# A change to a kernel

A Trainium2 kernel in raw Bass. Each change is traced through the code before it is run; then its result is given, and at the end why.

## The inputs

From the reference program:

~~~python
D_MODEL = 1024
BATCH = 1
SEQ = 1024
DEPTH = 1
N_META = 16
CHUNK = 128
Q_BLOCK = 128
PAD = CHUNK - N_META
D_SSD = 2 * D_MODEL
SSD_HEAD_DIM = 64
H_SSD = D_SSD // SSD_HEAD_DIM
SSD_GROUPS = 4
D_STATE = 128
CONV_K = 4
CONV_DIM = D_SSD + 2 * SSD_GROUPS * D_STATE
H_ATT = 16
ATT_HEAD_DIM = 64
D_ATT = H_ATT * ATT_HEAD_DIM
N_COLS = D_SSD + CONV_DIM + H_SSD + D_ATT + 3 * D_ATT + H_ATT + 2 * D_MODEL
EPS = 1e-6
PLE_DIM = 256
HEAD_DIM = 64
DIFF_HEADS = 4
DIFF_QK = 2 * HEAD_DIM
DIFF_V = 2 * HEAD_DIM
DIFF_WIDTH = DIFF_HEADS * DIFF_V
DIL_HEADS = 8
DIL_WIDTH = DIL_HEADS * HEAD_DIM
DIL_PATTERNS = ((128, 1), (512, 4), (2048, 16))
MIX_WIDTH = DIFF_WIDTH + DIL_WIDTH
NORM_EPS = 1e-6
MASK_VALUE = -1e30
IN_SPLIT_SIZES = (
    DIFF_HEADS * DIFF_QK,
    DIFF_HEADS * DIFF_QK,
    DIFF_WIDTH,
    DIL_WIDTH,
    DIL_WIDTH,
    DIL_WIDTH,
    MIX_WIDTH,
)
IN_WIDTH = sum(IN_SPLIT_SIZES)
_drawn_inputs = setup_inputs
def setup_inputs(seed=0):
    out = dict(first_inputs(seed))
    for name, value in second_inputs(seed + 1).items():
        if name != "x":
            out[name + "_2"] = value
    return out
def setup_inputs(seed=0):
    import zlib
    import numpy as np
    out = dict(_drawn_inputs(seed))
    spreads = {}
    factors = {'mix_norm_g_2': 6.635,
     'diff_q_norm_g_2': 8.0,
     'diff_k_norm_g_2': 8.0,
     'lambda_q1_2': 6.07,
     'lambda_k1_2': 4.399,
     'lambda_k2_2': 3.909,
     'diff_sub_norm_g_2': 8.0,
     'dil_q_norm_g_2': 8.0,
     'dil_k_norm_g_2': 8.0,
     'ple_norm_g_2': 8.0}
    for name, (base, spread) in spreads.items():
        noise = np.random.default_rng([zlib.crc32(name.encode()), seed]).standard_normal(out[name].shape)
        drawn = base * np.exp(spread * noise) if base else spread * noise
        out[name] = __import__('jax').numpy.asarray(drawn.astype(out[name].dtype))
    for name, factor in factors.items():
        out[name] = (out[name] * factor).astype(out[name].dtype)
    return out
~~~

## The kernel

This version passes the check below. Parts that the changes do not touch are left out, as marked.

~~~python
import concourse.bass as bass
from concourse import mybir
from contextlib import ExitStack
import math
F32 = mybir.dt.float32
F32R = mybir.dt.float32r
BF16 = mybir.dt.bfloat16
ALU = mybir.AluOpType
ACT = mybir.ActivationFunctionType
P = 128
D = 1024
T = 1024
META = 16
L = META + T
KT = D // P
# ... lines 16 to 21 left out
THIRDS = [(0, 348), (348, 696), (696, 1040)]
EARLY = 4
HALVES = [(META, META + 512), (META + 512, L)]
# ... lines 25 to 55 left out
def gemm_k(nc, out, w_hi, w_lo, a_hi, a_lo, k, kk=KT, first=True, final=True):
    nc.tensor.matmul(out, w_hi[:, k], a_hi, start=(k == 0 and first), stop=False)
    nc.tensor.matmul(out, w_hi[:, k], a_lo, start=False, stop=False)
    return nc.tensor.matmul(out, w_lo[:, k], a_hi, start=False, stop=(k == kk - 1 and final))
def gemm(nc, out, w_hi, w_lo, a_hi, a_lo, kk=KT):
    for k in range(kk):
        last = gemm_k(nc, out, w_hi, w_lo, a_hi(k), a_lo(k), k, kk)
# ... lines 63 to 66 left out
class Weights:
    def __init__(self, nc, ctx, src):
        self.nc, self.src, self.base = nc, src, -2
        self.raw = ctx.enter_context(nc.sbuf_tensor("w_raw", [P, 2, KT, P], F32))
        self.hi = ctx.enter_context(nc.sbuf_tensor("w_hi", [P, 2, KT, P], F32R))
        self.lo = ctx.enter_context(nc.sbuf_tensor("w_lo", [P, 2, KT, P], F32R))
        s = lambda n: ctx.enter_context(nc.semaphore("w_" + n))
        self.loaded = [s("loaded0"), s("loaded1")]
# ... lines 75 to 78 left out
        self.used = s("used")
# ... lines 80 to 82 left out
    def load(self, eng, i, per, n, row=None):
        m = i * per + (self.base + n + 2)
        eng.wait_ge(self.raw_free, m + 1)
        src = self.src[bass.ds(m if row is None else row, 1)].rearrange("a p k -> (a p) k")
        eng.dma_start(self.raw[:, n % 2].rearrange("p k n -> p (k n)"), src).then_inc(self.loaded[n % 2], 16)
    def split(self, eng, i, per, n):
        m = i * per + (self.base + n + 2)
        r = n % 2
        eng.wait_ge(self.loaded[r], i * (8 * per) + 8 * (self.base + n - r + 2) + 16)
        eng.wait_ge(self.used, m + 1)
        eng.sem_inc(self.turns, 1)
        self.nc.gpsimd.tensor_scalar(self.hi[:, r], self.raw[:, r], 1.0, 1.0, ALU.mult, ALU.mult).then_inc(self.hi_done, 1)
        eng.wait_ge(self.hi_done, m + 1)
        self.nc.gpsimd.tensor_tensor(self.lo[:, r], self.raw[:, r], self.hi[:, r].bitcast(F32),
                                     ALU.subtract).then_inc(self.ready, 1)
        eng.wait_ge(self.ready, m + 1)
        eng.sem_inc(self.raw_free, 1)
# ... lines 100 to 104 left out
def lead_phase(nc, K, xT, gain, u_hi, u_lo):
    NCH = CH + 1
    with ExitStack() as ctx:
# ... lines 108 to 114 left out
        turned, copied, squared, rooted, inverted, diag_ok, spread, scaled, hi_ok, lo_ok = (s(n) for n in
            ["turned", "copied", "squared", "rooted", "inverted", "diag", "spread", "scaled", "hi", "lo"])
        block = ctx.enter_context(nc.Block())
        ps = K.psum
# ... lines 119 to 221 left out
def ssd_phase(nc, K, u_hi, u_lo, sm):
    NCH, NP = CH + 1, 6 * 3
    with ExitStack() as ctx:
        sb = lambda n, sh, dt=F32: ctx.enter_context(nc.sbuf_tensor(n, sh, dt))
        W = K.W
# ... lines 227 to 230 left out
        feats = sb("conv_out", [P, 6, L])
# ... lines 232 to 235 left out
        sq = sb("squares", [P, 2, T])
# ... lines 237 to 244 left out
        y_ok, st_ok = s("y"), s("states")
        xdt_ok, cb_ok, seg_ok, m_ok = s("xdt"), s("cb"), s("seg"), s("m")
# ... lines 247 to 253 stand in the diff
        B = {n: tok(i, SM) for i, n in enumerate(["raw", "v", "e", "w", "l", "q", "t", "sp"])}
        adt, alast = tok(8, SSD_H), zf[:, NCH * SM * 8 + NCH * SSD_H:NCH * SM * 8 + 2 * NCH * SSD_H].rearrange("p (c n) -> p c n", c=NCH)
        row = lambda t, i: t[:, :, :, :].rearrange("p s h l -> p (s h l)")[0:SM, L * i:L * i + L]
        rows, ncT, eh, el = row(seg, 0), row(seg, 1), row(cd, 0), row(cd, 1)
        onesL = sq[:, :, :].rearrange("p a t -> p (a t)")[0:SM, 0:L]
        F = slice(SSD_H, SM)
        whi, wlo = sb("wdf_hi", [P, KT, SM], F32R), sb("wdf_lo", [P, KT, SM], F32R)
# ... lines 261 to 267 stand in the diff
            ["adt", "cum_mm", "combined", "back_mm", "back", "diff", "small"])
        fill_mm, fill_ok, fill_st = s("gate_mm"), s("gate_copied"), s("gate_stored")
        nc_ok, eh_ok, el_ok, acs_out, st = d("nc"), d("ech_hi"), d("ech_lo"), d("acs_out"), d("stored")
        block = ctx.enter_context(nc.Block())
        ps = K.psum
        bank = lambda n, w=512: ps[:, 512 * n:512 * n + w]
# ... lines 274 to 276 left out
        def groups(eng, one):
            for g in range(GROUPS):
# ... lines 279 to 286 stand in the diff
            for g in range(GROUPS):
                for n in range(10):
                    W.load(sp, g, 10, n)
                    if g == 0 and n == 5:
                        sp.wait_ge(back_ok, 2)
                        sp.dma_start(K.s["acs"], rows[0:SSD_H, META:L]).then_inc(acs_out, 16)
# ... lines 293 to 299 left out
            for i in range(EARLY):
                W.load(sp, GROUPS - 1, 10, 10 + i)
            sp.wait_ge(stored, 64 * GROUPS + 16)
# ... lines 303 to 309 stand in the diff
            W.split(pool, 0, 0, -1)
            for g in range(GROUPS):
                for n in range(6):
                    W.split(pool, g, 10, n)
                if g == 0:
                    pool.wait_ge(sm_ok, 1)
                for c in range(8):
                    Lc = META if c == 0 else P
# ... lines 318 to 322 left out
                    if c % 2 == 1:
                        W.split(pool, g, 10, 6 + c // 2)
            for i in range(EARLY - 2):
# ... lines 326 to 334 stand in the diff
                    if t >= 1:
                        pe.wait_ge(raw_ok, g * NP + 3 * t + j - 2)
                    if (g, t, j) == (0, 5, 2):
# ... lines 338 to 346 stand in the diff
                pe.wait_ge(w_split, 1)
                for j, (a, b) in enumerate(THIRDS):
                    gemm(nc, ps[0:SM, 512 * (3 + j):512 * (3 + j) + b - a], whi, wlo,
                         lambda k: u_hi[:, k, a:b], lambda k: u_lo[:, k, a:b]).then_inc(rows_mm, 1)
# ... lines 351 to 371 left out
            def one(g, more):
                for t in range(1, 6):
# ... lines 374 to 378 left out
                    if g == 0 and t == 4:
# ... lines 380 to 386 stand in the diff
                    if c >= 1:
                        pe.wait_ge(xdt_ok, g * 9 + c)
                    for f in range(4):
                        last = nc.tensor.transpose(ps[0:n, 1024 + P * f:1024 + P * f + P], feats[:, f, a:b], K.ident[:, :])
# ... lines 391 to 393 left out
                    if c >= 2:
                        pe.wait_ge(cb_ok, g * 8 + c - 1)
                    if c <= 7:
                        last = nc.tensor.transpose(ps[0:n, 1536:1536 + P], feats[:, 4, a:b], K.ident[:, :])
# ... lines 398 to 402 left out
                def zunit(u):
# ... lines 404 to 411 left out
                    gemm(nc, bank(0), W.hi[:, t % 2], W.lo[:, t % 2],
                         lambda k: u_hi[:, k, a:b], lambda k: u_lo[:, k, a:b]).then_inc(zproj, 1)
# ... lines 414 to 454 left out
                if more:
# ... lines 456 to 470 stand in the diff
        def _(act):
            act.sem_inc(rooted, 2)
# ... lines 473 to 477 left out
            def take(g, t):
                act.wait_ge(conv_ok, g * 6 + t + 1)
                for j, (a, b) in enumerate(THIRDS):
                    act.wait_ge(proj_ok, g * NP + 3 * t + j + 1)
                    if j == 2:
                        act.sem_inc(W.used, 1)
                    src = bank(6 + j if (g, t) == (0, 0) and j < 2 else 3 * (t % 2) + j, b - a)
                    nc.scalar.activation(raw[:, t % 2, 3 + a:3 + b], src, ACT.Copy).then_inc(raw_ok, 1)
            def one(g, more):
                def silu(t):
                    act.wait_ge(conv_ok, g * 6 + t + 3)
                    nc.scalar.activation(feats[:, t], feats[:, t], ACT.Silu).then_inc(silu_ok, 1)
# ... lines 490 to 509 left out
                for t in range(1, 6):
# ... lines 511 to 524 left out
                    elif t == 4:
                        act.wait_ge(back_mm, 1)
                        nc.scalar.activation(rows[:, META:L], ps[0:SM, 3072:4096], ACT.Copy).then_inc(back_ok, 1)
                        nc.scalar.activation(rows[:, 0:META], ps[0:SM, 512 * 5 + 400:512 * 5 + 400 + META], ACT.Copy).then_inc(back_ok, 1)
# ... lines 529 to 554 left out
                    nc.scalar.activation(z[:, f], z[:, f], ACT.Silu).then_inc(zsilu, 1)
                for f in range(4):
# ... lines 557 to 565 stand in the diff
                        if h == 1:
                            act.sem_inc(W.used, 1)
                        nc.scalar.activation(z[:, i, 512 * h:512 * h + 512], bank(2 * i + h), ACT.Copy).then_inc(fill_ok, 1)
                    act.wait_ge(fill_ok, 2 * i + 2)
# ... lines 570 to 576 stand in the diff
                if not more:
                    early_gate(1)
# ... lines 579 to 585 stand in the diff
            for j, (a, b) in enumerate(THIRDS):
                act.wait_ge(rows_mm, j + 1)
# ... lines 588 to 590 left out
        def _(dve):
# ... lines 592 to 595 left out
            sc = Chain(dve, dchn)
            def softplus():
                raw_, v, e, w, l, q, t, sp = (B[n] for n in ("raw", "v", "e", "w", "l", "q", "t", "sp"))
                dve.wait_ge(K.kept, 16 * KT)
                sc.link(nc.vector.memset(raw_, 0.0))
# ... lines 601 to 607 stand in the diff
                dve.wait_ge(exped, 1)
                ts(w, e, 1.0, None, ALU.add).then_inc(one_ok, 1)
                dve.wait_ge(one_ok, 1)
                sc.link(ts(t, w, -1.0, 1e-30, ALU.add, ALU.max))
# ... lines 612 to 617 left out
                sc.link(tt(t, t, q, ALU.add))
# ... lines 619 to 649 left out
            for g in range(GROUPS):
# ... lines 651 to 686 left out
                def decay_c(d):
# ... lines 688 to 690 left out
                    tt(cd[:, d % 3], cd[:, d % 3], feats[:, 5, a:b].unsqueeze(1).to_broadcast([P, HG, P]), ALU.mult).then_inc(cd_ok, 1)
                def mask(d):
                    dve.wait_ge(bturn, g * 9 + d + 1)
                    tt(cb[:, d % 2], ps[:, 1664:1664 + P], K.tri[:, :], ALU.mult).then_inc(cb_ok, 1)
                    dve.wait_ge(cb_ok, g * 8 + d)
                    dve.wait_ge(exp_ok, g * 8 + d)
                    tt(seg[:, d % 3], seg[:, d % 3], cb[:, d % 2].unsqueeze(1).to_broadcast([P, HG, P]), ALU.mult).then_inc(m_ok, 1)
                def carry(c):
# ... lines 699 to 704 left out
                        dve.wait_ge(y_ok, g * 8 + c - 1)
                    ch.link(tt(heads(state[:, c % 2]), heads(state[:, (c - 1) % 2]),
# ... lines 707 to 712 stand in the diff
                    for f in range(4):
                        last = stt(feats[:, f, a:b], feats[:, f, a:b], par[:, g, 30 + f:31 + f],
                                   ps[:, 512 * y_bank(c) + P * f:512 * y_bank(c) + P * (f + 1)], ALU.mult, ALU.add)
# ... lines 716 to 743 left out
                skip(8)
                dve.wait_ge(y1_ok, g * 8 + 8)
# ... lines 746 to 751 stand in the diff
                for f in range(4):
                    stt(feats[:, f, META:L], feats[:, f, META:L], par[:, g, 34 + f:35 + f], rms[:, :], ALU.mult, ALU.mult).then_inc(yf_ok, 1)
                dve.wait_ge(yf_ok, g * 4 + 4)
                assert ch.n == ch.per, ch.n
def ssd_out_phase(nc, K, u_hi, u_lo, res, late):
    NY = 16
    with ExitStack() as ctx:
        sb = lambda n, sh, dt=F32: ctx.enter_context(nc.sbuf_tensor(n, sh, dt))
        W = K.W
        yraw = sb("yo_raw", [P, NY, 512])
# ... lines 762 to 764 left out
        hi_ok, lo_ok, done, copied, stored = s("hi"), s("lo"), s("done"), s("copied"), K.pssd_st
# ... lines 766 to 768 left out
        ps = K.psum
# ... lines 770 to 772 left out
        def _(sp):
            for h in range(2):
                for k in range(NY):
                    W.load(sp, h, NY, k)
            sp.wait_ge(gate_st, 32)
        @block.gpsimd
        def _(pool):
# ... lines 780 to 786 stand in the diff
            W.wait(pe, 0, NY, -1)
            for h, (a, b) in enumerate(HALVES):
                gemm(nc, gate_bank(1, h), W.hi[:, 1], W.lo[:, 1], lambda k: u_hi[:, k, a:b], lambda k: u_lo[:, k, a:b]).then_inc(gate_mm, 1)
            for h in range(2):
                for f in range(8):
                    pe.wait_ge(copied, h * 8 + f + 1)
                    for p in range(2):
                        W.wait(pe, h, NY, 2 * f + p)
                        for k in range(KT):
                            if f == 0:
                                pe.wait_ge(lo_ok, h * NY + 8 * p + k + 1)
# ... lines 798 to 801 left out
        def _(act):
# ... lines 803 to 807 left out
            def split(h, k):
                act.wait_ge(y_in[k // 4], 16 * h + 16)
                nc.scalar.activation(y_hi[:, k], yraw[:, k], ACT.Copy).then_inc(hi_ok, 1)
            def release(n):
                act.wait_ge(done, n + 1)
                act.sem_inc(W.used, 1)
# ... lines 814 to 865 left out
def fox_phase(nc, K, u_hi, u_lo, fm):
# ... lines 867 to 897 left out
    with ExitStack() as ctx:
        sb = lambda n, sh, dt=F32: ctx.enter_context(nc.sbuf_tensor(n, sh, dt))
        W = K.W
# ... lines 901 to 919 left out
        stored = [s("stored0"), s("stored1")]
        carried, cleared = s("carried"), s("cleared")
        block = ctx.enter_context(nc.Block())
        ps = K.psum
# ... lines 924 to 933 left out
        def _(sp):
            def lines(g, r):
                for j in range(2):
                    src = nc_src[g, j:j + 1] if isinstance(g, int) else nc_src[bass.ds(g, 1), j]
                    sp.dma_start(ncb[:, j], src.to_broadcast([P, L])).then_inc(nc_in, 16)
# ... lines 939 to 947 left out
            def section(i, q):
# ... lines 949 to 952 left out
                for n in range(2, 4):
                    W.load(sp, i, 8, 4 + 4 * q + n)
# ... lines 955 to 958 left out
            for r in range(2):
                sp.wait_ge(K.pssd_st[r], 16 * 8)
# ... lines 961 to 966 stand in the diff
        def passes(one):
# ... lines 968 to 1226 left out
        def _(dve):
            def low(p, r, u):
                a, b = cols[u]
                dve.wait_ge(proj_act, index(p, u) + 1)
                hi, lo = ((q_hi, q_lo) if tile[u] == 0 else (k_hi, k_lo))
# ... lines 1232 to 1316 left out
def merge_phase(nc, K, u_hi, u_lo, fm, h_hi, h_lo):
    with ExitStack() as ctx:
        sb = lambda n, sh, dt=F32: ctx.enter_context(nc.sbuf_tensor(n, sh, dt))
        W = K.W
# ... lines 1321 to 1327 left out
        b_in, unit, sig_ok, g1_ok, g2_ok, gm, m_ok = s("bin"), s("unit"), s("sig"), s("g1"), s("g2"), s("gm"), s("m")
        stored = [s("stored0"), s("stored1")]
# ... lines 1330 to 1334 left out
        FULL = KT - EARLY // 2
        units_to = lambda f: 6 * min(f, FULL) + 2 * max(f - FULL, 0)
        out_bank = lambda f: 0 if f == KT - 1 else 2048
        block = ctx.enter_context(nc.Block())
        ps = K.psum
        def store(act, f):
            act.wait_ge(m_ok, f + 1)
            act.dma_start(K.s["merged"][f], pssd[:, f % 2]).then_inc(stored[f % 2], 16)
            if f + 2 < KT:
                act.wait_ge(stored[f % 2], 16 * (f // 2 + 1))
                act.dma_start(pssd[:, f % 2], K.s["pssd"][f + 2]).then_inc(p_in[f % 2], 16)
        @block.sync
        def _(sp):
            sp.dma_start(bias[:, :], K.d["gate_bias"]).then_inc(b_in, 16)
            for n in range(3 * KT - EARLY):
                W.load(sp, 0, 0, n)
# ... lines 1351 to 1359 stand in the diff
            for f in range(KT):
                for n in range(3) if f < FULL else [2]:
# ... lines 1362 to 1372 left out
                    for h in range(2):
                        if n < 2:
                            act_hi = lambda k: u_hi[:, k, META + 512 * h:META + 512 * (h + 1)]
                            act_lo = lambda k: u_lo[:, k, META + 512 * h:META + 512 * (h + 1)]
# ... lines 1377 to 1380 left out
                        gemm(nc, ps[:, o:o + 512], wh, wl, act_hi, act_lo).then_inc(unit, 1)
            for u in range(2):
                W.wait(pe, 0, 0, 3 * KT - EARLY + u)
# ... lines 1384 to 1390 stand in the diff
                nc.scalar.activation(h_hi[:, k, 0:512], head(k), ACT.Copy).then_inc(mh_ok, 1)
# ... lines 1392 to 1408 left out
            for f in range(KT):
                for n in range(2):
                    for h in range(2):
                        if f < FULL:
                            act.wait_ge(unit, 6 * f + 2 * n + h + 1)
                            if h == 1:
                                act.sem_inc(W.used, 1)
# ... lines 1416 to 1423 left out
                if f == KT - 2:
# ... lines 1425 to 1428 left out
                    act.wait_ge(unit, 6 * FULL - 2)
# ... lines 1430 to 1435 left out
                    high(7)
# ... lines 1437 to 1442 stand in the diff
        def _(dve):
# ... lines 1444 to 1455 left out
            def low(k):
                dve.wait_ge(mh_ok, k + 1)
                nc.vector.tensor_tensor(h_lo[:, k, 0:512], head(k), h_hi[:, k, 0:512].bitcast(F32), ALU.subtract).then_inc(ml_ok, 1)
            for f in range(KT):
# ... lines 1460 to 1467 left out
                for h in range(2):
                    c = slice(512 * h, 512 * (h + 1))
                    dve.wait_ge(unit, units_to(f + 1) - 1 + h)
# ... lines 1471 to 1480 left out
def post_phase(nc, K, a_hi, a_lo, o1, x1, row_of):
    UNITS = 2 * KT
# ... lines 1483 to 1487 left out
    with ExitStack() as ctx:
        sb = lambda n, sh, dt=F32: ctx.enter_context(nc.sbuf_tensor("o_" + n, sh, dt))
        W = K.W
        raw, o0, x0 = sb("raw", [P, KT, 512]), sb("first", [P, KT, 512]), sb("x", [P, KT, 512])
        sq, sqx, un, rs = sb("sq", [P, 2, 512]), sb("sqx", [P, 4, 512]), sb("un", [P, 2, 512]), sb("rs", [P, 512])
# ... lines 1493 to 1497 left out
        hi_ok, lo_ok, unit, copied, squared, summed = (s(n) for n in ["hi", "lo", "unit", "copied", "squared", "summed"])
        rooted, inverted, scaled, added, sqx_ok, sumx = (s(n) for n in ["rooted", "inverted", "scaled", "added", "sqx", "sumx"])
        un_ok, h_hi, h_lo, kept = s("un"), s("h_hi"), s("h_lo"), s("kept")
        block = ctx.enter_context(nc.Block())
        ps = K.psum
        bank = lambda n: ps[:, 512 * n:512 * n + 512]
        OUT, SUM0, SUMX, SUM1 = 6, 2, 3, 0
# ... lines 1505 to 1512 stand in the diff
            for k in range(KT):
                sp.dma_start(raw[:, k], K.s["merged"][k][:, SECOND]).then_inc(m_in[k], 16)
            for n in range(2, 4):
                W.load(sp, 0, 0, n, row_of(n + 2))
            for k in range(KT):
                sp.dma_start(x1(k), K.s["xT"][k][:, SECOND]).then_inc(x1_in, 16)
            for n in range(4, UNITS):
                W.load(sp, 0, 0, n, row_of(n + 2))
# ... lines 1521 to 1531 stand in the diff
            def total(u):
                pe.wait_ge(squared, u + 1)
                nc.tensor.matmul(bank(SUM1 if u // KT else SUM0), K.ones[:, :], sq[:, u % 2], start=(u % KT == 0), stop=(u % KT == KT - 1)).then_inc(summed, 1)
            def total_x(k):
                pe.wait_ge(sqx_ok, k + 1)
                nc.tensor.matmul(bank(SUMX), K.ones[:, :], sqx[:, k % 4], start=(k == 0), stop=(k == KT - 1)).then_inc(sumx, 1)
            pe.sem_inc(unit, 2)
            for u in range(2, UNITS):
# ... lines 1540 to 1549 left out
                last.then_inc(unit, 1)
# ... lines 1551 to 1558 left out
        def _(act):
# ... lines 1560 to 1562 left out
            def root(n, src):
                nc.scalar.activation(rs[:, :], src, ACT.Sqrt, scale=1.0 / D, bias=K.eps[:, 0:1]).then_inc(rooted, 1)
            for u in range(UNITS):
# ... lines 1566 to 1574 left out
                for k in squares_in.get(u, []):
                    act.wait_ge(added, k + 1)
                    least(act, sumx, k - 3)
                    nc.scalar.activation(sqx[:, k % 4], x0[:, k], ACT.Square).then_inc(sqx_ok, 1)
                if u == 13:
                    act.wait_ge(sumx, KT)
                    root(1, bank(SUMX))
                for k in highs_in.get(u, []):
# ... lines 1583 to 1589 stand in the diff
                nc.scalar.activation(o1(f) if u // KT else o0[:, f], bank(OUT + u % 2), ACT.Identity, scale=gain_o[:, f:f + 1]).then_inc(copied, 1)
        @block.vector
        def _(dve):
# ... lines 1593 to 1596 left out
            def invert(n):
                dve.wait_ge(rooted, n + 1)
                nc.vector.reciprocal(rs[:, :], rs[:, :]).then_inc(inverted, 1)
                dve.wait_ge(inverted, n + 1)
            def split(k):
                dve.wait_ge(h_hi, k + 1)
                tt(a_lo[:, k, FIRST], un[:, k % 2], a_hi[:, k, FIRST].bitcast(F32), ALU.subtract).then_inc(h_lo, 1)
# ... lines 1604 to 1629 left out
def mixers_phase(nc, K, u_hi, u_lo, strips, pt, S, o1, x1, row_of):
    PASSES, DIFF, U, SPAN = 8, 4, 16, 2 * T - P
# ... lines 1632 to 1684 left out
    with ExitStack() as ctx:
        sb = lambda n, sh, dt=F32: ctx.enter_context(nc.sbuf_tensor("a_" + n, sh, dt))
        W = K.W
# ... lines 1688 to 1691 left out
        sq, un = sb("sq", [P, 2, 512]), sb("un", [P, 2, 512])
# ... lines 1693 to 1700 left out
        gfull, gfree, sfull, sfree = s("proj_full"), s("proj_free"), s("small_full"), s("small_free")
        sq_ok, rs_ok, rs_c, un_ok, hi_ok, lo_ok = s("squared"), s("rs"), s("rs_chain"), s("scaled"), s("hi"), s("lo")
# ... lines 1703 to 1707 left out
        stored = [s(f"stored{i}") for i in range(3)]
# ... lines 1709 to 1711 left out
        ps = K.psum
# ... lines 1713 to 1746 left out
        def _(sp):
# ... lines 1748 to 1757 left out
            def store(p, h):
                n = 2 * p + h
                sp.wait_ge(y_ok, n + 1)
                sp.dma_start(K.s["mix"][p][:, 512 * h:512 * h + 512], zT[:, n % 3]).then_inc(stored[n % 3], 16)
            def load(n):
                W.load(sp, 0, 0, n, row_of(n + 2))
            def keep(ks):
# ... lines 1765 to 1772 stand in the diff
            load(3)
            keep(range(3, KT))
            for n in range(4, 9):
                load(n)
            for p in range(PASSES):
                q = p + 1
                if p == LAST:
                    sp.wait_ge(gfull, 8 * PASSES)
# ... lines 1781 to 1791 left out
                if p == LAST:
                    for k in range(LAST):
# ... lines 1794 to 1797 left out
                        sp.wait_ge(stored[2 * k % 3], 16 * (2 * k // 3) + 16)
                        sp.dma_start(mixed(k), K.s["mix"][k][:, 0:512]).then_inc(mix_in[k % 2], 16)
                if q < PASSES:
                    load(4 * q + 6)
                    load(4 * q + 7)
# ... lines 1803 to 1808 stand in the diff
        @block.gpsimd
        def _(pool):
            def split_rows(q, g):
                c = number_of(q, g)
                if g in (GK0, GK1):
                    at = slice(512 * g, 512 * g + 512)
                    hi, lo = k_hi[:, q % 2, at], k_lo[:, q % 2, at]
                    least(pool, st_ok, 16 * (q - 1))
                else:
                    n = 2 * q + g - GQ0
                    hi, lo = q_hi[:, n % 3], q_lo[:, n % 3]
                    least(pool, st_ok, 16 * (q - 1) + (8 if g == GQ1 else 0))
                pool.wait_ge(un_ok, c + 1)
                nc.gpsimd.tensor_copy(hi, un[:, c % 2]).then_inc(hi_ok, 1)
                pool.wait_ge(hi_ok, c + 1)
                nc.gpsimd.tensor_tensor(lo, un[:, c % 2], hi.bitcast(F32), ALU.subtract).then_inc(lo_ok, 1)
            opening = {1: 0, 2: 1, 3: 2, 4: 3, 5: 4, 7: 5, 9: 6}
            for p in range(-1, PASSES):
                q = p + 1
                for x in range(U):
                    if q < PASSES and x in normed_at(q):
                        split_rows(q, normed_at(q)[x])
                    if p < 0:
                        if x in opening:
                            W.split(pool, 0, 0, opening[x])
                    elif x == 0:
                        W.split(pool, 0, 0, 4 * p + 7)
                    elif x in (4, 8, 12) and q < PASSES:
                        W.split(pool, 0, 0, 4 * q + 3 + x // 4)
            pool.wait_ge(w_got, 16)
            pw4 = pw.rearrange("p (b c) -> p b c", b=4)
# ... lines 1840 to 1845 stand in the diff
                n = 8 * q + place(q, g)
                a = 512 * (g % 2)
                if k == 0:
                    least(pe, gfree, n - 1)
                    if q == 0 or g % 2 == 0:
                        W.wait(pe, 0, 0, tile_of(q, g))
                if n == KT // 2:
                    pe.wait_ge(lox_ok, k + 1)
                w = tile_of(q, g) % 2
                last = gemm_k(nc, gbank(n), W.hi[:, w], W.lo[:, w], u_hi[:, k, a:a + 512], u_lo[:, k, a:a + 512], k)
                if k == KT - 1:
                    last.then_inc(gfull, 1)
            def extra(it):
# ... lines 1859 to 1866 left out
                if kind == "S":
                    pe.wait_ge(sq_ok, number_of(q, g) + 1)
# ... lines 1869 to 1952 left out
            for p in range(-1, PASSES):
                q = p + 1
                for x in range(U):
                    X = nexts(p, x)
# ... lines 1957 to 1967 left out
                    for n, (g, k) in enumerate(gemms):
# ... lines 1969 to 1972 left out
                        for j in totals_x.get((x, n + 1), []) if p < 0 else []:
                            pe.wait_ge(sqx_ok, j + 1)
                            nc.tensor.matmul(ps[:, 512:1024], K.ones[:, :], sqx(j), start=(j == 0), stop=(j == KT - 1)).then_inc(sumx, 1)
# ... lines 1976 to 1991 left out
            for u in range(2):
                W.wait(pe, 0, 0, 36 + u)
# ... lines 1994 to 2000 stand in the diff
                n = 8 * q + place(q, g)
                act.wait_ge(gfull, n + 1)
                if ends_tile(q, g):
                    act.sem_inc(W.used, 1)
                if g <= GQ1:
                    c = number_of(q, g)
                    least(act, un_ok, c - 1)
                    nc.scalar.activation(sq[:, c % 2], gbank(n), ACT.Square).then_inc(sq_ok, 1)
# ... lines 2009 to 2131 left out
            for p in range(-1, PASSES):
                q = p + 1
                for x in range(U):
                    X = nexts(p, x)
# ... lines 2136 to 2173 left out
            serve(("D", PASSES - 1, 1))
            for n in range(13, 2 * KT):
# ... lines 2176 to 2181 stand in the diff
            def low_p(k):
                for h in range(2):
                    dve.wait_ge(p_hi_ok, 2 * k + h + 1)
                    tt(p_lo(k, h), ps[:, GB + 512 * h:GB + 512 * h + 512], p_hi(k, h).bitcast(F32), ALU.subtract).then_inc(p_lo_ok, 1)
            def low_mix(k):
                dve.wait_ge(mix_hi, k + 1)
                tt(u_lo[:, k, 0:512], mixed(k), u_hi[:, k, 0:512].bitcast(F32), ALU.subtract).then_inc(mix_lo, 1)
            def add(X):
# ... lines 2190 to 2196 left out
                tt(pt[:, X % 3], ps[:, score_bank(X):score_bank(X) + 1024].rearrange("p (j c) -> p j c", j=2), strip, ALU.add).then_inc(add_ok, 1)
            def scale(q, g):
# ... lines 2199 to 2204 left out
                stt(un[:, c % 2], un[:, c % 2], gain, sq[:, c % 2], ALU.mult, ALU.mult).then_inc(rs_c, 1)
                dve.wait_ge(step_ok, roots[it] + 1)
                dve.wait_ge(rs_c, c + 1)
                stt(un[:, c % 2], ms(it), 1.5, un[:, c % 2], ALU.add, ALU.mult).then_inc(un_ok, 1)
# ... lines 2209 to 2316 left out
            for p in range(-1, PASSES):
                q = p + 1
                for x in range(U):
                    X = nexts(p, x)
# ... lines 2321 to 2353 left out
def tail_phase(nc, K, xr, a_hi, a_lo):
    UNITS = 2 * KT
    roots_of = {1: [0, 1], 2: [2, 3], 3: [4, 5], 4: [6, 7]}
    half_of = lambda u: slice(512 * (u // KT), 512 * (u // KT) + 512)
    with ExitStack() as ctx:
        sb = lambda n, sh, dt=F32: ctx.enter_context(nc.sbuf_tensor("t_" + n, sh, dt))
        W = K.W
        raw = sb("raw", [P, KT, 512])
        sq, un, rs = sb("sq", [P, 2, 512]), sb("un", [P, 2, 512]), sb("rs", [P, 512])
# ... lines 2363 to 2367 left out
        hi_ok, lo_ok, unit, added, squared, summed = (s(n) for n in ["hi", "lo", "unit", "added", "squared", "summed"])
        rooted, inverted, scaled, r_hi, r_lo = (s(n) for n in ["rooted", "inverted", "scaled", "r_hi", "r_lo"])
        gate_mm, sig_ok, prod_ok, sum_ok, turned, copied = (s(n) for n in
            ["gate_mm", "sig", "prod", "sum", "turned", "copied"])
        stored = [s(f"stored{i}") for i in range(4)]
        block = ctx.enter_context(nc.Block())
        ps = K.psum
        GAIN = K.gains[:, 3 * KT:4 * KT]
        bank = lambda n: ps[:, 512 * n:512 * n + 512]
# ... lines 2377 to 2379 left out
        row_of = lambda c: W.row + c % KT + KT * (c // UNITS)
        @block.sync
        def _(sp):
# ... lines 2383 to 2387 left out
                    sp.dma_start(xr[:, :, 512:T], K.s["xT"].rearrange("k p t -> p k t")[:, :, 512:T]).then_inc(x1_in, 16)
# ... lines 2389 to 2396 stand in the diff
                sp.dma_start(raw[:, k], K.s["mix"][k][:, 512:T]).then_inc(mix_in[k], 16)
            back(1)
            for n in range(3, 2 * UNITS - 2):
                W.load(sp, 0, 0, n, row_of(n + 2))
                if 4 <= n < 4 + KT:
                    sp.dma_start(ple[:, n - 4], K.s["ple"][n - 4]).then_inc(ple_in[(n - 4) % 2], 16)
                if n >= UNITS + 3:
                    store(n - UNITS - 3)
            for v in range(UNITS - 5, UNITS):
                store(v)
            for i in range(4):
# ... lines 2408 to 2414 stand in the diff
            def total(u):
                pe.wait_ge(squared, u + 1)
                nc.tensor.matmul(bank(SUM + u // KT), K.ones[:, :], sq[:, u % 2], start=(u % KT == 0), stop=(u % KT == KT - 1)).then_inc(summed, 1)
# ... lines 2418 to 2424 left out
            pe.sem_inc(unit, 2)
            for u in range(2, UNITS):
# ... lines 2427 to 2433 left out
                last.then_inc(unit, 1)
# ... lines 2435 to 2437 left out
            for v in range(UNITS):
                f, c = v % KT, half_of(v)
                W.wait(pe, 0, 0, UNITS + v)
                if v < 2:
                    pe.wait_ge(added, UNITS - 1 + v)
# ... lines 2443 to 2455 left out
        def _(act):
# ... lines 2457 to 2459 left out
            def root(h):
                act.wait_ge(summed, KT * h + KT)
                least(act, scaled, KT * h)
                nc.scalar.activation(rs[:, :], bank(SUM + h), ACT.Sqrt, scale=1.0 / D, bias=K.eps[:, 0:1]).then_inc(rooted, 1)
# ... lines 2464 to 2466 left out
            def back(v):
                act.wait_ge(turned, v + 1)
                least(act, stored[v % 4], 16 * (v // 4))
                nc.scalar.activation(raw[:, v % 4], bank(TURN + v % 2), ACT.Copy).then_inc(copied, 1)
            for u in range(UNITS):
# ... lines 2472 to 2475 left out
                    root(0)
# ... lines 2477 to 2483 stand in the diff
            act.wait_ge(lo_ok, KT)
            for v in range(UNITS):
# ... lines 2486 to 2490 left out
                act.sem_inc(W.used, 1)
# ... lines 2492 to 2497 left out
        def _(dve):
# ... lines 2499 to 2502 left out
            def invert(h):
                dve.wait_ge(rooted, h + 1)
# ... lines 2505 to 2535 left out
def program(nc, d, s):
    K = Kernel(d, s)
    with ExitStack() as top:
        sb = lambda n, sh, dt=F32: top.enter_context(nc.sbuf_tensor(n, sh, dt))
        K.psum = top.enter_context(nc.psum_tensor("psum", [P, 4096], F32))
        K.ident, K.ones = sb("ident", [P, P]), sb("ones", [P, P])
        K.eps = sb("eps", [P, 1])
        K.pairs = sb("pairs", [P, P])
        K.neglam, K.outgain = sb("neglam", [P, 1]), sb("outgain", [P, 1])
        K.gains = sb("gains", [P, 4 * KT])
        K.W = Weights(nc, top, K.d["w_all"])
        uh = sb("u_h", [P, 2 * KT * L], F32R)
        u_hi, u_lo = (uh[:, i * KT * L:(i + 1) * KT * L].rearrange("p (k t) -> p k t", k=KT) for i in range(2))
        h_hi, h_lo = (uh[:, i * KT * T:(i + 1) * KT * T].rearrange("p (k t) -> p k t", k=KT) for i in range(2))
        K.kept = top.enter_context(nc.semaphore("xT_kept"))
        K.pssd_st = [top.enter_context(nc.semaphore(f"pssd_stored{r}")) for r in range(2)]
# ... lines 2552 to 2606 left out
    I = {k: np.asarray(v) for k, v in inputs.items()}
# ... lines 2608 to 2679 left out
~~~

## The check

Each version is built for the chip and then run in the instruction-level simulator with its race detector on. The run must end, and the outputs must be finite and agree with the reference within bounds. A version can fail by a data race, a semaphore race, a deadlock, NaN or inf, wrong values, a read of memory that it has not written, or a refusal by the build. The simulator fills memory that was never written with NaN and refuses most reads of bytes that still belong to an earlier tile.

## Change 1, to the kernel above

~~~diff
--- before.py
+++ after.py
@@ -247,7 +247,7 @@
         rowexp_ok, cd_ok = s("rowexp"), s("c_decay")
         h_ok, y1_ok = s("h"), s("y1")
         b_ok, exp_ok, xst_ok = s("btok"), s("exp"), s("xst")
-        u_ok, sq_ok, norm_sum, rooted, yf_ok, stored = s("u"), s("sq"), s("normsum"), s("rooted"), s("yf"), s("stored")
+        u_ok, sq_ok, paired, norm_sum, rooted, yf_ok, stored = s("u"), s("sq"), s("paired"), s("normsum"), s("rooted"), s("yf"), s("stored")
         dchain = s("dve_chain")
         zf = z[:, :, :].rearrange("p f t -> p (f t)")
         tok = lambda i, w: zf[:, NCH * SM * i:NCH * SM * i + NCH * w].rearrange("p (c n) -> p c n", c=NCH)
@@ -261,7 +261,7 @@
         wraw = rms[:, 0:KT * SM].rearrange("p (k n) -> p k n", k=KT)
         brow, sgn, arow, aneg = rms[:, 512:512 + SM], rms[:, 576:576 + SM], rms[:, 640:640 + SSD_H], rms[:, 704:704 + SSD_H]
         d = lambda n: semaphore(nc, ctx, "dtf_" + n)
-        w_in, w_hi, w_split, dchn = d("loaded"), d("whigh"), d("wsplit"), d("dve")
+        w_in, wdf_in, w_hi, w_split, dchn = d("loaded"), d("wdf_loaded"), d("whigh"), d("wsplit"), d("dve")
         rows_mm, rows_ok, tok_mm, abs_ok, one_ok, exped, logged, aexp = (d(n) for n in
             ["rows_mm", "rows", "tok_mm", "abs", "one_plus", "exped", "logged", "a_exp"])
         adt_ok, cum_mm, comb_ok, back_mm, back_ok, diff_ok, sm_ok = (d(n) for n in
@@ -279,8 +279,8 @@
                 one(g, g + 1 < GROUPS)
         @block.sync
         def _(sp):
+            sp.dma_start(wraw, K.d["wdf"]).then_inc(wdf_in, 16)
             sp.dma_start(par[:, :, :], K.d["conv_par"]).then_inc(par_in, 16)
-            sp.dma_start(wraw, K.d["wdf"]).then_inc(w_in, 16)
             sp.dma_start(brow, K.d["dtf_bias"].to_broadcast([P, SM])).then_inc(w_in, 16)
             sp.dma_start(arow, K.d["a_log"].to_broadcast([P, SSD_H])).then_inc(w_in, 16)
             sp.sem_inc(stored, 16)
@@ -303,7 +303,7 @@
             sp.wait_ge(fill_st, 16 * (EARLY - 2))
         @block.gpsimd
         def _(pool):
-            pool.wait_ge(w_in, 48)
+            pool.wait_ge(wdf_in, 16)
             nc.gpsimd.tensor_copy(whi[:, :, :], wraw).then_inc(w_hi, 1)
             pool.wait_ge(w_hi, 1)
             nc.gpsimd.tensor_tensor(wlo[:, :, :], wraw, whi[:, :, :].bitcast(F32), ALU.subtract).then_inc(w_split, 1)
@@ -326,9 +326,10 @@
                 W.split(pool, GROUPS - 1, 10, 10 + i)
         @block.tensor
         def _(pe):
-            def project(g, t):
+            def project(g, t, js=range(3)):
                 W.wait(pe, g, 10, t)
-                for j, (a, b) in enumerate(THIRDS):
+                for j in js:
+                    a, b = THIRDS[j]
                     if (g, t) == (0, 0) and j < 2:
                         pe.sem_inc(proj_ok, 1)
                         continue
@@ -338,9 +339,10 @@
                         pe.wait_ge(back_ok, 2)
                     gemm(nc, bank(3 * (t % 2) + j, b - a), W.hi[:, t % 2], W.lo[:, t % 2],
                          lambda k: u_hi[:, k, a:b], lambda k: u_lo[:, k, a:b]).then_inc(proj_ok, 1)
-            def early_gate(i):
+            def early_gate(i, hs=(0, 1)):
                 W.wait(pe, GROUPS - 1, 10, 10 + i)
-                for h, (a, b) in enumerate(HALVES):
+                for h in hs:
+                    a, b = HALVES[h]
                     gemm(nc, bank(2 * i + h), W.hi[:, i % 2], W.lo[:, i % 2],
                          lambda k: u_hi[:, k, a:b], lambda k: u_lo[:, k, a:b]).then_inc(fill_mm, 1)
             def project_rows():
@@ -380,7 +382,7 @@
                         cumulate()
                     if g == 0 and t == 5:
                         turn_back()
-                    project(g, t)
+                    project(g, t, (1, 2) if g and t == 1 else range(3))
                 def front(c):
                     a, b = chunk_cols(c)
                     n = b - a
@@ -456,15 +458,20 @@
                     project(g + 1, 0)
                 else:
                     early_gate(0)
-                for f in range(4):
-                    pe.wait_ge(sq_ok, g * 4 + f + 1)
+                for i in range(2):
+                    if i == 1 and more:
+                        pe.wait_ge(cb_ok, g * 8 + 8)
+                        project(g + 1, 1, (0,))
+                    elif i == 1:
+                        early_gate(1, (0,))
+                    pe.wait_ge(paired, g * 2 + i + 1)
                     for h in range(2):
-                        last = nc.tensor.matmul(bank(7 - h), K.ones[:, :], sq[:, f % 2, 512 * h:512 * (h + 1)],
-                                                start=(f == 0), stop=(f == 3))
+                        last = nc.tensor.matmul(bank(7 - h), K.ones[:, :], sq[:, i, 512 * h:512 * (h + 1)],
+                                                start=(i == 0), stop=(i == 1))
                     last.then_inc(norm_sum, 1)
                 if not more:
                     for i in range(1, EARLY - 1):
-                        early_gate(i)
+                        early_gate(i, (1,) if i == 1 else (0, 1))
             project(0, 0)
             groups(pe, one)
         @block.scalar
@@ -557,9 +564,11 @@
                     if f == 2 and more:
                         take(g + 1, 0)
                     act.wait_ge(u_ok, g * 4 + f + 1)
-                    if f >= 2:
-                        act.wait_ge(norm_sum, g * 4 + f - 1)
-                    nc.scalar.activation(sq[:, f % 2], feats[:, f, META:L], ACT.Square).then_inc(sq_ok, 1)
+                    if f == 2:
+                        act.wait_ge(paired, g * 2 + 1)
+                    if f == 3:
+                        act.wait_ge(norm_sum, g * 2 + 1)
+                    nc.scalar.activation(sq[:, (0, 1, 1, 0)[f]], feats[:, f, META:L], ACT.Square).then_inc(sq_ok, 1)
                 def early_gate(i):
                     for h in range(2):
                         act.wait_ge(fill_mm, 2 * i + h + 1)
@@ -570,7 +579,7 @@
                     act.dma_start(K.s["gates"][i], z[:, i]).then_inc(fill_st, 16)
                 if not more:
                     early_gate(0)
-                act.wait_ge(norm_sum, g * 4 + 4)
+                act.wait_ge(norm_sum, g * 2 + 2)
                 for h in range(2):
                     nc.scalar.activation(rms[:, 512 * h:512 * (h + 1)], bank(7 - h), ACT.Sqrt, scale=1.0 / 512,
                                          bias=K.eps[:, 0:1]).then_inc(rooted, 1)
@@ -579,7 +588,7 @@
                 for f in range(4):
                     act.wait_ge(yf_ok, g * 4 + f + 1)
                     act.dma_start(y_dst[g, f], feats[:, f, META:L]).then_inc(stored, 16)
-            act.wait_ge(w_in, 48)
+            act.wait_ge(w_in, 32)
             nc.scalar.activation(aneg, arow, ACT.Exp).then_inc(aexp, 1)
             take(0, 0)
             act.wait_ge(K.kept, 16 * KT)
@@ -601,7 +610,7 @@
                 dve.wait_ge(tok_mm, 1)
                 nc.vector.tensor_copy(raw_[0:META, 0, :], ps[0:META, 3072:3072 + SM])
                 sc.link(nc.vector.tensor_copy(raw_[:, 1:, :], ps[:, 3072 + SM:3072 + SM * NCH].rearrange("p (c n) -> p c n", n=SM)))
-                dve.wait_ge(w_in, 48)
+                dve.wait_ge(w_in, 32)
                 sc.link(tt(v, raw_, brow.unsqueeze(1).to_broadcast([P, NCH, SM]), ALU.add))
                 sc.link(tt(v, v, sgn.unsqueeze(1).to_broadcast([P, NCH, SM]), ALU.mult))
                 stt(e, v, -1.0, v, ALU.mult, ALU.max).then_inc(abs_ok, 1)
@@ -707,6 +716,9 @@
                                sm[:, g, 3, c].unsqueeze(2).to_broadcast([P, HG, 64]), ALU.mult))
                     dve.wait_ge(st_ok, g * 8 + c + 1)
                     tt(state[:, c % 2], state[:, c % 2], bank(7), ALU.add).then_inc(h_ok, 1)
+                def pair(i):
+                    dve.wait_ge(sq_ok, g * 4 + 2 * i + 2)
+                    tt(sq[:, i], sq[:, i], sq[:, 1 - i], ALU.add).then_inc(paired, 1)
                 def skip(c):
                     a, b = chunk_cols(c)
                     dve.wait_ge(y_ok, g * 8 + c)
@@ -746,6 +758,9 @@
                 for f in range(4):
                     dve.wait_ge(zsilu, g * 4 + f + 1)
                     tt(feats[:, f, META:L], feats[:, f, META:L], z[:, f], ALU.mult).then_inc(u_ok, 1)
+                    if f == 2:
+                        pair(0)
+                pair(1)
                 dve.wait_ge(rooted, g * 2 + 4)
                 ch.link(nc.vector.reciprocal(rms[:, :], rms[:, :]))
                 dve.wait_ge(sq_ok, g * 4 + 4)
@@ -780,7 +795,7 @@
             for n in (-2, -1):
                 W.split(pool, 0, NY, n)
             for h in range(2):
-                for n in range(NY):
+                for n in range(NY - h):
                     W.split(pool, h, NY, n)
         @block.tensor
         def _(pe):
@@ -961,6 +976,7 @@
                 sp.wait_ge(stored[r], 16 * PAIRS + 16 - 16 * r)
         @block.gpsimd
         def _(pool):
+            W.split(pool, 0, 4, -1)
             for h in range(PAIRS):
                 for n in range(4):
                     W.split(pool, h, 4, n)
@@ -1351,9 +1367,11 @@
                 if n == 4:
                     sp.wait_ge(last_ok, 3)
                     sp.dma_start(early[:, :, :], K.s["gates"].rearrange("i p t -> p i t")).then_inc(early_in, 16)
+            for n in range(2):
+                W.load(sp, 0, 0, 3 * KT - EARLY + n)
         @block.gpsimd
         def _(pool):
-            for n in range(3 * KT - EARLY):
+            for n in range(3 * KT - EARLY + 1):
                 W.split(pool, 0, 0, n)
         @block.tensor
         def _(pe):
@@ -1384,7 +1402,9 @@
                 for k in range(KT):
                     if u == 0:
                         pe.wait_ge(ml_ok, k + 1)
-                    gemm_k(nc, ps[:, 3072 + 512 * u:3584 + 512 * u], W.hi[:, u], W.lo[:, u], h_hi[:, k, 0:512], h_lo[:, k, 0:512], k)
+                    last = gemm_k(nc, ps[:, 3072 + 512 * u:3584 + 512 * u], W.hi[:, u], W.lo[:, u], h_hi[:, k, 0:512], h_lo[:, k, 0:512], k)
+                if u == 0:
+                    last.then_inc(unit, 1)
         @block.scalar
         def _(act):
             def high(k):
@@ -1437,6 +1457,8 @@
                 act.wait_ge(unit, units_to(f + 1))
                 act.sem_inc(W.used, 1)
             store(act, KT - 1)
+            act.wait_ge(unit, units_to(KT) + 1)
+            act.sem_inc(W.used, 1)
             for f in (KT - 2, KT - 1):
                 act.wait_ge(stored[f % 2], 64)
         @block.vector
@@ -1505,8 +1527,6 @@
         gain_o, gain_h = K.gains[:, KT:2 * KT], K.gains[:, 2 * KT:3 * KT]
         @block.sync
         def _(sp):
-            for n in range(2):
-                W.load(sp, 0, 0, n, row_of(n + 2))
             sp.dma_start(x0[:, :, :], K.s["xT"].rearrange("k p t -> p k t")[:, :, FIRST]).then_inc(x0_in, 16)
             sp.dma_start(lam[:, :, :].rearrange("p a b -> p (a b)"), K.d["lambdas"].to_broadcast([P, 256])).then_inc(lam_in, 16)
             sp.dma_start(par[:, :], K.d["par_diff"]).then_inc(lam_in, 16)
@@ -1521,11 +1541,13 @@
                 for k in squares_in.get(n - 1, []):
                     sp.wait_ge(added, k + 1)
                     sp.dma_start(K.s["xT"][k][:, FIRST], x0[:, k]).then_inc(kept, 16)
+            for n in range(UNITS, UNITS + 2):
+                W.load(sp, 0, 0, n, row_of(n + 2))
             sp.wait_ge(x1_in, 16 * KT)
             sp.wait_ge(kept, 16 * KT)
         @block.gpsimd
         def _(pool):
-            for n in range(UNITS):
+            for n in range(1, UNITS):
                 W.split(pool, 0, 0, n)
         @block.tensor
         def _(pe):
@@ -1583,7 +1605,8 @@
                     act.wait_ge(un_ok, k + 1)
                     nc.scalar.activation(a_hi[:, k, FIRST], un[:, k % 2], ACT.Copy).then_inc(h_hi, 1)
                 act.wait_ge(unit, u + 1)
-                act.sem_inc(W.used, 1)
+                if u >= 1:
+                    act.sem_inc(W.used, 1)
                 least(act, summed, u - 1)
                 nc.scalar.activation(sq[:, u % 2], bank(OUT + u % 2), ACT.Square).then_inc(squared, 1)
                 f = u % KT
@@ -1765,8 +1788,6 @@
                 for k in ks:
                     sp.wait_ge(addx_ok, k + 1)
                     sp.dma_start(K.s["xT"][k][:, 512:T], x1(k)).then_inc(kept, 16)
-            load(0)
-            load(1)
             load_strips(0)
             load(2)
             keep(range(3))
@@ -1803,6 +1824,8 @@
                 store(p, 0)
                 if q + 1 < PASSES:
                     load(4 * q + 8)
+            load(36)
+            load(37)
             store(PASSES - 1, 1)
             for i in range(3):
                 sp.wait_ge(stored[i], 16 * len(range(i, 2 * PASSES, 3)))
@@ -1840,6 +1863,7 @@
             nc.gpsimd.tensor_copy(pw_hi, pw4).then_inc(w_hi_ok, 1)
             pool.wait_ge(w_hi_ok, 1)
             nc.gpsimd.tensor_tensor(pw_lo, pw4, pw_hi.bitcast(F32), ALU.subtract).then_inc(w_lo_ok, 1)
+            W.split(pool, 0, 0, 36)
         @block.tensor
         def _(pe):
             def project(q, g, k):
@@ -1994,7 +2018,9 @@
                 for k in range(KT):
                     if u == 0:
                         pe.wait_ge(mix_lo, k + 1)
-                    gemm_k(nc, ps[:, 512 * u:512 * u + 512], W.hi[:, u], W.lo[:, u], u_hi[:, k, 0:512], u_lo[:, k, 0:512], k)
+                    last = gemm_k(nc, ps[:, 512 * u:512 * u + 512], W.hi[:, u], W.lo[:, u], u_hi[:, k, 0:512], u_lo[:, k, 0:512], k)
+                if u == 0:
+                    last.then_inc(gfull, 1)
         @block.scalar
         def _(act):
             def empty(q, g):
@@ -2176,6 +2202,8 @@
                 take_ple(n)
             for f in range(2):
                 act.wait_ge(ple_st[f], 64)
+            act.wait_ge(gfull, 8 * PASSES + 1)
+            act.sem_inc(W.used, 1)
         @block.vector
         def _(dve):
             tt, stt = nc.vector.tensor_tensor, nc.vector.scalar_tensor_tensor
@@ -2389,8 +2417,6 @@
             def store(v):
                 sp.wait_ge(copied, v + 1)
                 sp.dma_start(out[v % KT, v // KT], raw[:, v % 4].rearrange("p (c n) -> p c n", n=P)).then_inc(stored[v % 4], 16)
-            for n in range(2):
-                W.load(sp, 0, 0, n, row_of(n + 2))
             back(0)
             W.load(sp, 0, 0, 2, row_of(4))
             for k in range(KT):
@@ -2408,7 +2434,7 @@
                 sp.wait_ge(stored[i], 64)
         @block.gpsimd
         def _(pool):
-            for n in range(2 * UNITS - 2):
+            for n in range(1, 2 * UNITS - 2):
                 W.split(pool, 0, 0, n)
         @block.tensor
         def _(pe):
@@ -2477,7 +2503,8 @@
                 for k in roots_of.get(u - KT - 1, []):
                     normed_high(0, k)
                 act.wait_ge(unit, u + 1)
-                act.sem_inc(W.used, 1)
+                if u >= 1:
+                    act.sem_inc(W.used, 1)
                 act.wait_ge(added, u + 1)
                 least(act, summed, u - 1)
                 nc.scalar.activation(sq[:, u % 2], xr[:, u % KT, half_of(u)], ACT.Square).then_inc(squared, 1)
~~~

### Trace

1. Hunks in order.
   - ssd: new semaphores `paired` and `wdf_in`. The `wdf` DMA moves onto `wdf_in`, and the `w_in` waits drop from 48 to 32.
   - ssd PE: `project` takes `js`, `early_gate` takes `hs`. Third 0 of (g+1, 1) goes to bank 3 and half 0 of gate 1 to bank 2, both between the two norm-sum trips. Norm sums fall from four trips to two.
   - ssd ACT: squares use slots 0,1,1,0. ssd DVE: `pair(i)` adds the two `sq` slots.
   - ssd_out to fox: one split moves across.
   - merge to post, mixers to tail: two loads, one split and one release move earlier, with extra increments of `unit` and `gfull`. post to mixers: two loads only.

2. `w_in`. Are bytes read without their DMA? `brow` and `arow` are the two DMAs left on `w_in`, 32 in all, and both readers wait for 32. `wraw` is read only by the two pool instructions, after `wdf_in` 16. The later ACT write of `rms` follows `w_split`, the PE row gemms and `rows_mm`. Closed.

3. `sq` slots, group g. f=0 writes slot 0 and f=1 slot 1. `pair(0)` waits `sq_ok` 4g+2 and writes slot 0 = 0+1. f=2 overwrites slot 1 after `paired` 2g+1, so after that read. f=3 overwrites slot 0 after `norm_sum` 2g+1, so after PE has read it. `pair(1)` waits `sq_ok` 4g+4 and writes slot 1 = slot 1 + slot 0. PE trip i reads slot i. The sum holds all four squares with start at i=0 and stop at i=1. Next group's f=0 comes after ACT's wait for `norm_sum` 2g+2, which covers PE's slot 1 read and, through `paired`, DVE's slot 0 read. The values equal the old ones apart from rounding order.

4. Is there a cycle? DVE issues u for f=0,1,2 and then waits for the squares of f=0,1, which need only `u_ok` up to 4g+2. ACT at f=2 runs `take(g+1, 0)`, whose gemms PE issued before the norm loop. PE trip 0 waits for `paired` 2g+1, which does not need that take. PE then projects third 0 of t=1 with `raw_ok` (g+1)*18+3+0-2, i.e. +1: the first copy of `take(g, 5)`, since ACT starts `raw_ok` at 3, and that copy depends on nothing PE still owes. ACT's f=3 needs `norm_sum` 2g+1, issued before that project. `pair(1)` then releases trip 1. No cycle.

5. Bank 3 in that window. `bank(3*(1%2)+0)` is columns 1536 to 2047, holding the b transpose at 1536 and cb at 1664, which `mask` reads. The new wait `cb_ok` g*8+8 covers the last mask. Other readers? PE has already passed `paired` 2g+1. That increment follows every `skip` on DVE, and its `sq_ok` follows ACT's chunk work, each engine being a strict FIFO with completion increments. The norm sums sit open in banks 6 and 7; `start` clears only its own 2 KiB bank, as the Trainium skill's PSUM page says, so the interleaved group harms nothing. For the last group, bank 2 gets the same cover, and later halves land in banks 3, 4 and 5.

6. Order of counts. `proj_ok` is positional: third 0 first, then at t=1 with g nonzero `(1, 2)`. For g=0, `range(3)`, since nothing preceded it. `more` holds for g=0..2, giving early thirds for groups 1..3, matching `if g and t == 1`. `fill_mm` order is gate 0 halves 0,1, then gate 1 half 0, half 1: unchanged. Weights: unit 1 of g+1 is split 9 of g, which requires release of z unit 9; ACT does that before the squares. Unit 11 for gate 1 is likewise split 9 of the last group and needs no release by `early_gate(0)`. Closed.

7. Weights arithmetic. `m = base + n + 2` for both load and split. A split of m needs `used` m+1, consistent with two initial credits and release of unit m-2. Fox `W.split(pool, 0, 4, -1)` gives m = base'+1; the dropped one was base+16+15+2 = base+33. With base' = base+32 they match. Its `loaded[1]` threshold is 8*base'+16, and the old one 128+8*(base+16)+16, the same number. PE in ssd_out needs only units through base+31, so nothing there starves.

8. Merge: 20 units, then post units 0 and 1 as 20 and 21. Split 20 is m = base+22, equal to post's n=0, and overwrites slot 0, so it needs post unit 0 released. PE increments `unit` once more after the u=0 gemm: `units_to(8)` = 36+4 = 40, so 41, and ACT waits for 41. `last` is set at k=7, the final matmul. Post's ACT skips its u=0 release, so `used` totals agree. Slot 1 is not touched by split 20. Loads 20 and 21 need splits 18 and 19; split 19 needs release of merge unit 19, which ACT gives after the last f. No cycle.

9. Which row do those loads fetch? They use default row m = base_post+2 and +3, against the old `row_of(2)`, `row_of(3)`. Loads 18 and 19 already take default rows for post units 0 and 1, so a run in the shape of tail's `row_of` (`W.row + c % KT + KT*(c//UNITS)`) continues correctly. Post's and mixers' `row_of` are defined in left-out lines. Post's 18, 19 and mixers' 38, 39 follow the existing 16, 17 and 36, 37; under tail's formula 18 gives row +10, mixers' unit 2. This rests on an unseen definition.

10. Post to mixers: loads 16 and 17 need splits 14 and 15, both made by post's pool (`range(1, 16)`). They sit at the end of SP's stream, and the DVE and ACT work they depend on does not need later SP work. Mixers' opening still splits 0.

11. Mixers to tail: loads 36 and 37 need splits 34 and 35; 35 happens at p=7, x=0 (`4*p+7`), so `store(7,1)` behind them is not blocked for ever. `gfull` ran to 64; the new increment makes 65, and ACT waits 65 last, after its PLE work. Split 36 overwrites slot 0 after that release. PE's u section waits `mix_lo` and splits 34, 35 only, so pool's last wait can be met. Tail begins at split 1 and skips one release; its load 2 needs split 0, now done. Loads in flight cross the block end, but `w_raw` and the `loaded` counts persist.

12. Weighing: no fault is found. The riskiest new access is the early third into bank 3, closed by `pe.wait_ge(cb_ok, g * 8 + 8)` with `paired` ahead of it. The remaining risk is the unseen `row_of` for the moved loads, which would show as wrong values. The forecast is a pass.

Verdict before the run: it passes the check (chance of passing: 85 in 100).

### Result

The version passed the check. It also gave the right result on a Trainium2 chip.

## Why change 1 passed

A near version failed with a semaphore race:

~~~text
SemaphoreRace: PE (I-17014) increments semaphore 106:w_used from 130 to 131 and is not ordered after Pool (I-15964)'s wait for it >= 130, which can be met by Activation (I-17241) (incremented it to 130) and also by this update: on hardware the wait may pass after either.
~~~

From that version to this one:

~~~diff
--- before.py
+++ after.py
@@ -1405,5 +1405,5 @@
                     last = gemm_k(nc, ps[:, 3072 + 512 * u:3584 + 512 * u], W.hi[:, u], W.lo[:, u], h_hi[:, k, 0:512], h_lo[:, k, 0:512], k)
                 if u == 0:
-                    last.then_inc(W.used, 1)
+                    last.then_inc(unit, 1)
         @block.scalar
         def _(act):
@@ -1458,4 +1458,6 @@
                 act.sem_inc(W.used, 1)
             store(act, KT - 1)
+            act.wait_ge(unit, units_to(KT) + 1)
+            act.sem_inc(W.used, 1)
             for f in (KT - 2, KT - 1):
                 act.wait_ge(stored[f % 2], 64)
@@ -2019,5 +2021,5 @@
                     last = gemm_k(nc, ps[:, 512 * u:512 * u + 512], W.hi[:, u], W.lo[:, u], u_hi[:, k, 0:512], u_lo[:, k, 0:512], k)
                 if u == 0:
-                    last.then_inc(W.used, 1)
+                    last.then_inc(gfull, 1)
         @block.scalar
         def _(act):
@@ -2201,4 +2203,6 @@
             for f in range(2):
                 act.wait_ge(ple_st[f], 64)
+            act.wait_ge(gfull, 8 * PASSES + 1)
+            act.sem_inc(W.used, 1)
         @block.vector
         def _(dve):
~~~

It holds because every printed run-time increment of `W.used` around the phase ends comes from ACT.

Split 20 in merge, and split 36 in mixers, overwrite weight slot 0. They must follow PE's last matmul on the next phase's unit 0. Merge needs `used` to gain 21 releases: 20 for its own units, plus one. PE signals on `unit`, ACT waits for `units_to(KT) + 1`, which is 36 + 4 + 1 = 41, and then does `act.sem_inc(W.used, 1)`. Mixers does the same through `gfull`, 64 + 1 = 65.

The near version put `last.then_inc(W.used, 1)` on PE. PE's u = 0 matmuls do not wait for ACT's release of the last merge unit. Pool's wait for 130 could therefore be met by ACT's increment or by PE's, as the message says. The message names no phase. Merge is likely: split 19 is the last that needs only merge releases, and PE's extra increment is the next count. The message does not name the mixers site: its code had the same form, but there PE's u = 0 matmuls wait for `mix_lo`, which comes after ACT's last release.

The deciding rule fits the message: an increment ordered neither after a wait that it could also meet nor after the increments which that wait counted is a race. The relayed increment in merge removes it, since ACT issues it after its earlier releases. This version also gave the right result on a chip; the near version on a chip is not run.

The trace in hindsight. Step 8 comes nearest: it follows the extra `unit` increment to ACT's wait for 41 and finds the release totals equal. Step 11 does the same for 65. Neither asks which engines may increment `W.used`, which is the real risk. Step 12 names bank 3 as the riskiest access instead. Step 9 rested on the unprinted `row_of` of post and mixers; the right outputs settle that doubt. Step 5's cover for chunk readers also leans partly on left-out lines, and the pass agrees with it.

To carry over. When a slot release is moved across a phase boundary, check that each increment of the counting semaphore, by the same engine or by a second one, is ordered, for each wait that it could meet but that does not count it, after that wait or after the increments which the wait counted; equal totals are not enough.
